# A change to a kernel

A Trainium2 kernel in Tile for eight cores. Each change is traced through the code before it is run; then its result is given, and at the end why.

## The inputs

From the reference program:

~~~python
D_MODEL = 2048
BATCH = 1
SEQ = 256
DEPTH = 1
SCONV_DIM = D_MODEL // 2
CONV_K = 3
POOL_DIM = D_MODEL // 2
POOL_WINDOWS = (2, 4, 8, 16)
POOL_GROUPS = len(POOL_WINDOWS)
POOL_GROUP_DIM = POOL_DIM // POOL_GROUPS
ATT_HEADS = 8
HEAD_DIM = 128
ATT_DIM = ATT_HEADS * HEAD_DIM
MOBA_BLOCK = 256
MOBA_TOPK = 3
QUERY_CHUNK = 32
N_BRANCH = 3
IN_DIM = 3 * SCONV_DIM + POOL_DIM + 3 * ATT_DIM + N_BRANCH * D_MODEL
D_FF = 5632
RMS_EPS = 1e-6
kernel_name = 'hybrid_conv_pool_moba_macaron'
_drawn_inputs = setup_float32
def setup_float32(seed: int = 0) -> dict:
    key = jax.random.key(0)
    ks = jax.random.split(key, 20)
    f32 = jnp.float32
    def w(k, shape, fan_in):
        return jax.random.normal(k, shape, f32) * (fan_in ** -0.5)
    def gain(k, shape, noise):
        return 1.0 + noise * jax.random.normal(k, shape, f32)
    L = DEPTH
    return {
        'x': jax.random.normal(ks[0], (BATCH, SEQ, D_MODEL), f32),
        'ffn1_norm': gain(ks[1], (L, D_MODEL), 0.05),
        'ffn1_w_in': w(ks[2], (L, D_MODEL, 2 * D_FF), D_MODEL),
        'ffn1_w_out': w(ks[3], (L, D_FF, D_MODEL), D_FF),
        'mix_norm': gain(ks[4], (L, D_MODEL), 0.05),
        'mix_w_in': w(ks[5], (L, D_MODEL, IN_DIM), D_MODEL),
        'conv_w': w(ks[6], (L, CONV_K, SCONV_DIM), CONV_K),
        'conv_w_out': w(ks[7], (L, SCONV_DIM, D_MODEL), SCONV_DIM),
        'pool_w': w(ks[8], (L, POOL_GROUPS, POOL_GROUP_DIM, POOL_GROUP_DIM), POOL_GROUP_DIM),
        'pool_scale': gain(ks[9], (L, POOL_DIM), 0.1),
        'pool_w_out': w(ks[10], (L, POOL_DIM, D_MODEL), POOL_DIM),
        'attn_w_out': w(ks[11], (L, ATT_DIM, D_MODEL), ATT_DIM),
        'mix_w_out': w(ks[12], (L, D_MODEL, D_MODEL), D_MODEL),
        'ffn2_norm': gain(ks[13], (L, D_MODEL), 0.05),
        'ffn2_w_in': w(ks[14], (L, D_MODEL, 2 * D_FF), D_MODEL),
        'ffn2_w_out': w(ks[15], (L, D_FF, D_MODEL), D_FF),
        'final_norm': gain(ks[16], (D_MODEL,), 0.05),
    }
def setup_float32(seed=0):
    import zlib
    import numpy as np
    out = dict(_drawn_inputs(seed))
    spreads = {}
    factors = {'ffn2_norm': 3.404}
    for name, (base, spread) in spreads.items():
        noise = np.random.default_rng([zlib.crc32(name.encode()), seed]).standard_normal(out[name].shape)
        drawn = base * np.exp(spread * noise) if base else spread * noise
        out[name] = __import__('jax').numpy.asarray(drawn.astype(out[name].dtype))
    for name, factor in factors.items():
        out[name] = (out[name] * factor).astype(out[name].dtype)
    return out
def setup_inputs():
    return {k: jnp.asarray(v).astype(jnp.bfloat16) for k, v in setup_float32(0).items()}
~~~

## The kernel

This version passes the check below.

~~~python
import numpy as np
import ml_dtypes
import concourse.bass as bass
from concourse import mybir
from concourse.masks import make_identity
BF = mybir.dt.bfloat16
F32 = mybir.dt.float32
I32 = mybir.dt.int32
ACT = mybir.ActivationFunctionType
ALU = mybir.AluOpType
AX = mybir.AxisListType
ALL8 = ("core_a", "core_b", "hbm")
GROUPS = [list(range(8))]
EPS = 1e-6
WINDOW = 2.5
WINDOW_FIRST = 3.0
WINDOW_LAST = 2.1
WINDOW_D2 = 2.3
def input_shard_spec():
    return {
        "ffn1_w_out": (None, ALL8, None),
        "ffn2_w_out": (None, None, ALL8),
        "final_norm": (ALL8,),
        "mix_w_out": (None, ALL8, None),
        "conv_w": (None, None, ("core_a", "core_b")),
        "conv_w_out": (None, None, ALL8),
        "pool_w_out": (None, None, ALL8),
        "attn_w_out": (None, None, ALL8),
        "pool_w": (None, ("core_a", "core_b"), None, "hbm"),
        "pool_scale": (None, ALL8),
    }
def _tables():
    q = np.arange(128)
    db = (q[:, None] + 128) - np.arange(256)[None, :]
    dist = np.where(db >= 0, -db, -1e30).astype(np.float32)
    bb = np.zeros((8, 128, 640), np.float32)
    inv = np.zeros((8, 24), np.float32)
    for r in range(8):
        bb[r, :, :256] = dist
        w = (2, 4, 8, 16)[r // 2]
        cnt = np.minimum(np.arange(256) + 1, w).astype(np.float32)
        inv[r, :17] = 1.0 / cnt[:17]
        for g in range(2):
            slope = 2.0 ** -(r // 2 * 2 + g + 1)
            inv[r, 17 + g] = 128.0 ** -0.5 / slope
            inv[r, 19 + g] = slope
        inv[r, 21 + r % 2] = 1.0
        s = q[:, None]
        win = ((s <= q[None, :]) & (s > q[None, :] - w)).astype(np.float32)
        for h in range(2):
            bb[r, :, 256 + 128 * h:384 + 128 * h] = win - np.eye(128) * cnt[None, 128 * h:128 * h + 128]
        bb[r, :, 512:] = ((s - 128) > q[None, :] - w).astype(np.float32)
    bb = bb.astype(ml_dtypes.bfloat16)
    return bb, inv
def _pos(k):
    return 8 * (k % 2) + k // 2
def _tile_at(pos):
    return 2 * (pos % 8) + pos // 8
def kernel(tc, ins, outs):
    nc = tc.nc
    x = ins["x"]
    out = outs[0]
    bb_np, inv_np = _tables()
    bb_d = nc.inline_tensor(bb_np, name="bbtab")
    inv_d = nc.inline_tensor(inv_np, name="invtab")
    with (
        tc.sbuf_pool(name="wpool", bufs=1) as wp,
        tc.sbuf_pool(name="cpool", bufs=1) as cp,
        tc.sbuf_pool(name="apool", bufs=2) as ap,
        tc.sbuf_pool(name="spool", bufs=2) as sp,
        tc.psum_pool(name="psum", bufs=8) as pp,
    ):
        def bank(shape=(128, 512), dt=F32):
            return pp.tile(list(shape), dt, name="pb", tag="pb")
        xt = [wp.tile([128, 2048], BF, name="xtok%d" % h, tag=t) for h, t in enumerate(("w_pool_w_out", "w_g"))]
        vecs = cp.tile([128, 128], BF, name="vecs")
        vec0 = cp.tile([16, 128], BF, name="vec0")
        epst = cp.tile([128, 1], F32, name="epst")
        ones = cp.tile([128, 128], BF, name="ones")
        ident = cp.tile([128, 128], BF, name="ident")
        nc.vector.memset(ones[:], 1.0 / 2048)
        nc.vector.memset(epst[:], EPS)
        nc.vector.memset(vecs[:], 0.0)
        make_identity(nc, ident[:])
        for h in range(2):
            if h == 1:
                nc.sync.dma_start(out=vec0[:], in_=ins["ffn1_norm"][0, :].rearrange("(t p) -> t p", p=128))
            for j in range(2):
                (nc.sync, nc.scalar)[j].dma_start(out=xt[h][:, j * 1024:(j + 1) * 1024], in_=x[0, h * 128:(h + 1) * 128, j * 1024:(j + 1) * 1024])
        pid = nc.sync.partition_id()
        for i, n in enumerate(("mix_norm", "ffn2_norm")):
            nc.gpsimd.dma_start(out=vecs[16 * i:16 * i + 16, :], in_=ins[n][0, :].rearrange("(t p) -> t p", p=128))
        for g in range(2):
            nc.gpsimd.dma_start(out=vecs[64 + 3 * g:67 + 3 * g, :], in_=ins["conv_w"][0, :, 128 * g:128 * g + 128])
        nc.gpsimd.dma_start(out=vecs[70:71, :], in_=ins["pool_scale"][:, :])
        wq = []
        window = [WINDOW_FIRST]
        def wdma(out, in_, us):
            d = nc.sync.dma_start(out=out, in_=in_)
            flight = 0.0
            for p, c in reversed(wq):
                flight += c
                if flight > window[0]:
                    tc.add_manual_dep(d.ins, p.ins.name, mybir.DependencyInfo(mybir.DependencyClass.Sync, mybir.DependencyReason.DATA), reason="bounded prefetch")
                    break
            wq.append((d, us))
        def load_u(name, n):
            w = ins[name]
            wu = wp.tile([128, 16, 1408], BF, name="wu", tag="wu")
            def piece(k0, k1, c0, c1, s):
                wdma(wu[:, k0:k1, 704 * s + c0:704 * s + c1],
                     w[0, 128 * k0:128 * k1, bass.ds(pid * 704 + 5632 * s + c0, c1 - c0)].rearrange("(k p) c -> p k c", p=128),
                     (k1 - k0) * (c1 - c0) / 1290)
            for kk in range(0, 16, n):
                if n == 2 and kk == 8:
                    window[0] = WINDOW_LAST
                for k in (0, 2) if n == 4 and kk == 0 else (kk,):
                    m = 2 if kk == 0 else n
                    piece(k, k + m, 0, 384, 0)
                    piece(k, k + m, 0, 320, 1)
            for kk in range(0, 16, n):
                piece(kk, kk + n, 384, 704, 0)
            for kk in range(0, 16, n):
                piece(kk, kk + n, 320, 704, 1)
            return wu
        wd = wp.tile([128, 6, 2048], BF, name="wd", tag="wd")
        nc.vector.memset(wd[0:64, 5, :], 0.0)
        def load_d(name):
            w, d = ins[name], wd
            for j in range(4):
                c = slice(512 * j, 512 * j + 512)
                for k0, k1 in ((0, 2), (2, 4), (4, 5)):
                    wdma(d[:, k0:k1, c], w[0, 64 + 128 * k0:64 + 128 * k1, c].rearrange("(k p) c -> p k c", p=128), 0.4 * (k1 - k0))
                wdma(d[64:128, 5, c], w[0, 0:64, c], 0.2)
        wu = load_u("ffn1_w_in", 4)
        load_d("ffn1_w_out")
        window[0] = WINDOW
        mw = ins["mix_w_in"]
        def load_p(tile_ap, col, n=4):
            for k in range(0, 16, n):
                wdma(tile_ap[:, k:k + n, :], mw[0, 128 * k:128 * (k + n), bass.ds(col, 256)].rearrange("(k p) c -> p k c", p=128), 0.2 * n)
        w_r = [wp.tile([128, 16, 256], BF, name="w_r%d" % i) for i in range(3)]
        w_p = wp.tile([128, 16, 256], BF, name="w_p")
        pair = pid // 2
        role = pid % 2
        w_pw = wp.tile([128, 2, 128], BF, name="w_pw")
        load_p(w_r[0], role * 4096 + pair * 256, 4)
        xo = ap.tile([32, 2048], BF, name="xo", tag="send")
        wdma(xo[0:16, :], x[0, bass.ds(pid * 16, 16), :], 0.2)
        wdma(xo[16:32, :], x[0, bass.ds(pid * 16 + 128, 16), :], 0.2)
        load_p(w_r[1], role * 4096 + pair * 256 + 1024, 2)
        load_p(w_r[2], role * 4096 + pair * 256 + 2048, 2)
        load_p(w_p, pair * 256 + 3072, 2)
        wdma(w_pw[:], ins["pool_w"][0, 0, :, :].rearrange("(k p) c -> p k c", p=128), 0.36)
        bb = cp.tile([128, 640], BF, name="bb")
        wdma(bb[:], bb_d[bass.ds(pid, 1), :, :].rearrange("o p f -> (o p) f"), 0.5)
        inv = cp.tile([128, 24], F32, name="inv")
        wdma(inv[:], inv_d[bass.ds(pid, 1), :].to_broadcast([128, 24]), 0.1)
        w_g, w_bo, w_mo = [], [], []
        def load_d2():
            t = wp.tile([128, 44, 256], BF, name="wd2", tag="wd")
            w = ins["ffn2_w_out"][0].rearrange("(r q) c -> q r c", q=704)
            def tail():
                for r in range(8):
                    wdma(t[16 * r:16 * r + 16, 40:44, :], ins["ffn2_w_out"][0, 704 * r:704 * r + 64, :].rearrange("(c p) f -> p c f", p=16), 0.1)
            for k in range(5):
                if k == 2:
                    tail()
                dst = t[:, 0:16, :].rearrange("p (r k) c -> p r k c", k=2)[:, :, k, :] if k < 2 else t[:, 16:40, :].rearrange("p (r k) c -> p r k c", k=3)[:, :, k - 2, :]
                for r in range(0, 8, 2):
                    wdma(dst[:, r:r + 2, :], w[64 + 128 * k:192 + 128 * k, r:r + 2, :], 0.4)
            return t
        def load_gates():
            g = wp.tile([128, 3, 16, 256], BF, name="wg", tag="w_g")
            for i in range(3):
                w_g.append(g[:, i])
                load_p(w_g[i], pid * 256 + 7168 + 2048 * i)
            for n in ("conv_w_out", "pool_w_out", "attn_w_out"):
                t = wp.tile([128, 8, 256], BF, name="wo_" + n, tag="w_" + n)
                for k in range(0, 8, 4):
                    wdma(t[:, k:k + 4, :], ins[n][0, 128 * k:128 * k + 512, :].rearrange("(k p) c -> p k c", p=128), 0.8)
                w_bo.append(t)
        def load_mo():
            t = wp.tile([128, 2, 2048], BF, name="wmo", tag="w_mo")
            for k in range(2):
                for j in range(2):
                    c = slice(1024 * j, 1024 * j + 1024)
                    wdma(t[:, k, c], ins["mix_w_out"][0, 128 * k:128 * k + 128, c], 0.8)
            w_mo.append(t)
        actT = []
        for h in range(2):
            t = cp.tile([128, 6, 128], BF, name="act%d" % h)
            nc.vector.memset(t[0:64, 5, :], 0.0)
            actT.append(t)
        gv = cp.tile([128, 128], F32, name="gv")
        g0 = cp.tile([128, 16], F32, name="g0")
        G = [g0[:], gv[:, 0:16], gv[:, 16:32]]
        hx = [wp.tile([128, 16, 128], BF, name="hx%d" % h, tag=t) for h, t in enumerate(("w_conv_w_out", "w_attn_w_out"))]
        def load_gains():
            p = bank((128, 128), BF)
            nc.tensor.transpose(p[:], vecs[:], ident[:])
            nc.vector.tensor_copy(gv[:, 0:32].rearrange("p (i b a) -> p i b a", b=2, a=8), p[:, 0:32].rearrange("p (i a b) -> p i b a", b=2, a=8))
            nc.vector.tensor_copy(gv[:, 64:71], p[:, 64:71])
        warm = cp.tile([128, 1], F32, name="warm")
        def sqrt_table():
            nc.scalar.activation(warm[:], epst[:], ACT.Sqrt)
        def warm_up():
            sqrt_table()
            p = bank((128, 128))
            for i in range(25):
                nc.tensor.matmul(p[:], ones[:], ones[:], start=True, stop=True)
        def first_gain():
            p = bank((128, 16), BF)
            nc.tensor.transpose(p[:], vec0[:], ident[0:16, 0:16])
            nc.vector.tensor_copy(g0[:], p[:])
        def x_stats(h):
            junk = ap.tile([128, 2048], BF, name="junk", tag="send")
            ssq = sp.tile([128, 2], F32, name="ssq")
            for j in range(2):
                c = slice(1024 * j, 1024 * j + 1024)
                nc.scalar.activation(junk[:, c], xt[h][:, c], ACT.Square, accum_out=ssq[:, j:j + 1])
            return ssq
        def x_rstd(ssq, name):
            ms = sp.tile([128, 1], F32, name="ms")
            nc.vector.tensor_reduce(out=ms[:], in_=ssq[:], op=ALU.add, axis=AX.X)
            nc.scalar.activation(ms[:], ms[:], ACT.Sqrt, bias=epst[:], scale=1.0 / 2048)
            rs = sp.tile([128, 1], F32, name="rs")
            nc.vector.reciprocal(rs[:], ms[:])
            nc.vector.tensor_scalar(out=rs[:], in0=rs[:], scalar1=2048.0, scalar2=None, op0=ALU.mult)
            dg = sp.tile([128, 2, 128], BF, name=name, bufs=1)
            nc.vector.tensor_scalar(out=dg[:, 0, :], in0=ident[:], scalar1=rs[:], scalar2=None, op0=ALU.mult)
            nc.vector.scalar_tensor_tensor(out=dg[:, 1, :], in0=ident[:], scalar=rs[:], in1=dg[:, 0, :], op0=ALU.mult, op1=ALU.subtract)
            return dg
        def x_spread(bc, h, dg):
            p = bank((128, 128))
            for j in range(2):
                nc.tensor.matmul(p[:], ones[:], dg[:, j, :], start=j == 0, stop=j == 1)
            nc.vector.tensor_copy(bc[:, h, :], p[:])
        def xpose(h):
            pts = [bank((128, 8, 128), BF) for j in range(2)]
            for kk in range(16):
                nc.tensor.transpose(pts[kk // 8][:, kk % 8, :], xt[h][:, kk * 128:kk * 128 + 128], ident[:])
            return pts
        def x_evict(h, pts, q):
            j, k0 = q // 2, q % 2 * 4
            nc.vector.tensor_tensor(out=hx[h][:, 4 * q:4 * q + 4, :], in0=pts[j][:, k0:k0 + 4, :], in1=G[0][:, 4 * q:4 * q + 4].unsqueeze(2).to_broadcast([128, 4, 128]), op=ALU.mult)
        res = [cp.tile([128, 16, 16], F32, name="res%d" % h) for h in range(2)]
        def load_res():
            po = bank((128, 16, 32), BF)
            for k in range(16):
                nc.tensor.transpose(po[:, _pos(k), :], xo[:, k * 128:k * 128 + 128], ident[0:32, 0:32])
            for h in range(2):
                nc.vector.tensor_copy(res[h][:], po[:, :, 16 * h:16 * h + 16])
        def hk_x(ht):
            return lambda k: ht[:, k, :]
        def hk_g(ht):
            return lambda k: ht[:, :, _pos(k), :]
        def mm_up(wu, ps, cols, hk, ks):
            for i, c in enumerate(cols):
                for k in ks:
                    nc.tensor.matmul(ps[:, i, :], wu[:, k, c:c + 128], hk(k), start=k == 0 and i == 0, stop=k == 15 and i == len(cols) - 1)
        CA0 = (0, 128, 256)
        CB0 = (768, 896)
        CA1 = (384, 512, 640)
        CB1 = (1024, 1152, 1280)
        def glu0(h, sil, pa, pb, after=None):
            nc.scalar.activation(sil[0:64, 0:3, :], pa[64:128, 0:3, :], ACT.Silu)
            nc.scalar.activation(sil[64:128, 0:2, :], pa[0:64, 1:3, :], ACT.Silu)
            nc.scalar.activation(sil[64:128, 5, :], pa[0:64, 0, :], ACT.Silu)
            if after is not None:
                after()
            nc.vector.tensor_tensor(out=actT[h][:, 0:2, :], in0=sil[:, 0:2, :], in1=pb[:, 0:2, :], op=ALU.mult)
        def scaled(bch, t, n):
            nc.vector.tensor_tensor(out=t, in0=t, in1=bch.unsqueeze(1).to_broadcast([128, n, 128]), op=ALU.mult)
        def first_up0(wu, hks, bc, between):
            sils = [new_sil() for h in range(2)]
            pas = [bank((128, 4, 128)) for h in range(2)]
            pbs = [bank((128, 4, 128)) for h in range(2)]
            for k0, k1 in ((0, 2), (2, 4), (4, 8), (8, 12), (12, 16)):
                for cols, banks in ((CA0, pas), (CB0, pbs)):
                    for h in range(2):
                        mm_up(wu, banks[h], cols, hks[h], range(k0, k1))
                if k1 == 12:
                    between()
            for h in range(2):
                scaled(bc[:, h, :], pas[h][:, 0:3, :], 3)
                glu0(h, sils[h], pas[h], pbs[h], lambda: scaled(bc[:, h, :], sils[h][:, 0:2, :], 2))
            return sils
        def first_up1a(wu, hk, h, sil, bch):
            pa = bank((128, 4, 128))
            mm_up(wu, pa, CA1, hk, range(16))
            scaled(bch, pa[:, 0:3, :], 3)
            nc.scalar.activation(sil[0:64, 3:5, :], pa[64:128, 0:2, :], ACT.Silu)
            nc.scalar.activation(sil[64:128, 2:5, :], pa[0:64, 0:3, :], ACT.Silu)
            nc.vector.tensor_tensor(out=actT[h][64:128, 5, :], in0=sil[64:128, 5, :], in1=pa[64:128, 2, :], op=ALU.mult)
            scaled(bch, sil[:, 2:5, :], 3)
        def first_up1b(wu, hk, h, sil):
            pb = bank((128, 4, 128))
            mm_up(wu, pb, CB1, hk, range(16))
            nc.vector.tensor_tensor(out=actT[h][:, 2:5, :], in0=sil[:, 2:5, :], in1=pb[:, 0:3, :], op=ALU.mult)
        def new_sil():
            return sp.tile([128, 6, 128], BF, name="sil", tag="sil")
        def up0(wu, hks, order, between=None, after=None):
            sils = {h: new_sil() for h in hks}
            pas = {h: bank((128, 4, 128)) for h in hks}
            pbs = {h: bank((128, 4, 128)) for h in hks}
            for h, k0, k1 in order:
                if h < 0:
                    between()
                    continue
                ks = range(k0, k1)
                mm_up(wu, pas[h], CA0, hks[h], ks)
                mm_up(wu, pbs[h], CB0, hks[h], ks)
            for h in hks:
                glu0(h, sils[h], pas[h], pbs[h], after)
            return sils
        def up1(wu, hk, h, sil, mid=None, part=None, early=None):
            pa, k0 = part or (bank((128, 4, 128)), 0)
            if early is not None:
                mm_up(wu, pa, CA1, hk, range(k0, 9))
                early()
                k0 = 9
            mm_up(wu, pa, CA1, hk, range(k0, 16))
            nc.scalar.activation(sil[0:64, 3:5, :], pa[64:128, 0:2, :], ACT.Silu)
            nc.scalar.activation(sil[64:128, 2:5, :], pa[0:64, 0:3, :], ACT.Silu)
            if part is not None:
                sqrt_table()
            if mid is not None:
                mid()
            nc.vector.tensor_tensor(out=actT[h][64:128, 5, :], in0=sil[64:128, 5, :], in1=pa[64:128, 2, :], op=ALU.mult)
            pb = bank((128, 4, 128))
            mm_up(wu, pb, CB1, hk, range(16))
            nc.vector.tensor_tensor(out=actT[h][:, 2:5, :], in0=sil[:, 2:5, :], in1=pb[:, 0:3, :], op=ALU.mult)
        def down(w, nk, rhs, engs="bbbb", mid=None):
            snd = ap.tile([128, 8, 16, 16], BF, name="snd", tag="send")
            for n in range(4):
                if mid is not None and n in mid:
                    mid[n]()
                ps = bank((128, 4, 128))
                kg = ((0, 1, 5), (2, 3, 4)) if nk == 6 else (range(nk),)
                last = kg[-1][-1]
                for ks in kg:
                    if mid is not None and ks[0] == 2 and (n, 1) in mid:
                        mid[n, 1]()
                    for c in range(4):
                        ct = 4 * n + 2 * (c % 2) + c // 2
                        for k in ks:
                            nc.tensor.matmul(ps[:, c, :], w[:, k, ct * 128:ct * 128 + 128], rhs(k), start=k == 0 and c == 0, stop=k == last and c == 3)
                for b in range(2):
                    dst = snd[:, :, 8 * b + 2 * n:8 * b + 2 * n + 2, :].rearrange("p s c t -> p c s t")
                    src = ps[:, 2 * b:2 * b + 2, :].rearrange("p c (s t) -> p c s t", t=16)
                    if engs[n] == "a" or (engs[n] == "b" and b == 0):
                        nc.scalar.copy(dst, src)
                    else:
                        nc.vector.tensor_copy(dst, src)
            return snd
        def down_halves(w, rhs, at, mid):
            snd = ap.tile([128, 8, 16, 16], BF, name="snd", tag="send")
            pss = [bank((128, 4, 128)) for n in range(4)]
            for i, ks in enumerate(((0, 1, 5), (2, 3, 4))):
                for n in range(4):
                    if (i, n) == (0, at):
                        mid()
                    for c in range(4):
                        ct = 4 * n + 2 * (c % 2) + c // 2
                        for k in ks:
                            nc.tensor.matmul(pss[n][:, c, :], w[:, k, ct * 128:ct * 128 + 128], rhs(k), start=k == 0 and c == 0, stop=k == 4 and c == 3)
                    if i == 1:
                        for b in range(2):
                            dst, src = snd[:, :, 8 * b + 2 * n:8 * b + 2 * n + 2, :].rearrange("p s c t -> p c s t"), pss[n][:, 2 * b:2 * b + 2, :].rearrange("p c (s t) -> p c s t", t=16)
                            if n == 3 and b == 1:
                                nc.vector.tensor_copy(dst, src)
                            else:
                                nc.scalar.copy(dst, src)
            return snd
        def reduce_scatter(cc, snd, rcv):
            sem = cc.free.pop(0)
            n = cc.remote_dma_broadcast_einops(rcv[:], snd[:].rearrange("p s c t -> p s (c t)"), remote_sem=sem, rearrange="R p S f -> S p R f")
            cc.wait_inc(sem, n, acquire=[rcv[:]])
            return rcv
        def all_gather(cc, src, rcv):
            sem = cc.free.pop(0)
            n = cc.remote_dma_broadcast_einops(rcv[:], src, remote_sem=sem, repeat="R p f -> S p R f")
            cc.wait_inc(sem, n, acquire=[rcv[:]])
            return rcv
        def exchange(outs_, sems, stream):
            return tc.collective(replica_groups=GROUPS, shared_outs=[t[:] for t in outs_], sems=sems, stream=stream)
        def rsqrt(ps, w):
            v = sp.tile([128, w], F32, name="nv")
            nc.vector.tensor_scalar(out=v[:], in0=ps[:], scalar1=EPS, scalar2=None, op0=ALU.add)
            i = sp.tile([128, w], I32, name="ni")
            nc.vector.tensor_scalar(out=i[:], in0=v[:].bitcast(I32), scalar1=1, scalar2=None, op0=ALU.logical_shift_right)
            nc.vector.tensor_scalar(out=i[:], in0=i[:], scalar1=-1.0, scalar2=float(0x5F3759DF), op0=ALU.mult, op1=ALU.add)
            y = i[:].bitcast(F32)
            for n in range(2):
                t = sp.tile([128, w], F32, name="nt%d" % n)
                y2 = sp.tile([128, w], F32, name="ny%d" % n)
                nc.vector.tensor_tensor(out=t[:], in0=y, in1=y, op=ALU.mult)
                nc.vector.scalar_tensor_tensor(out=t[:], in0=t[:], scalar=-0.5, in1=v[:], op0=ALU.mult, op1=ALU.mult)
                nc.vector.scalar_tensor_tensor(out=y2[:], in0=t[:], scalar=1.5, in1=y, op0=ALU.add, op1=ALU.mult)
                y = y2[:]
            return y2
        def fold1(rcv, h, scale, g):
            fold1a(rcv)
            return fold1b(rcv, h, scale, g)
        def fold1a(rcv):
            nc.vector.tensor_tensor(out=rcv[:, 0:4, :], in0=rcv[:, 0:4, :], in1=rcv[:, 4:8, :], op=ALU.add)
            nc.vector.tensor_tensor(out=rcv[:, 0:2, :], in0=rcv[:, 0:2, :], in1=rcv[:, 2:4, :], op=ALU.add)
        def fold1b(rcv, h, scale, g):
            r2 = res[h][:].rearrange("p c t -> p (c t)")
            for j in range(2):
                nc.vector.scalar_tensor_tensor(out=r2, in0=rcv[:, j, :], scalar=scale, in1=r2, op0=ALU.mult, op1=ALU.add)
            sq = sp.tile([128, 16, 16], BF, name="sq", bufs=1)
            nc.scalar.activation(sq[:], res[h][:], ACT.Square)
            gx = sp.tile([128, 16, 16], F32, name="gx", bufs=1)
            nc.vector.tensor_tensor(out=gx[:], in0=res[h][:], in1=g.unsqueeze(2).to_broadcast([128, 16, 16]), op=ALU.mult)
            return sq, gx
        def fold2(sqgx, fast=False):
            sq, gx = sqgx
            pq = bank((128, 16, 16))
            nc.tensor.matmul(pq[:], ones[:], sq[:], start=True, stop=True)
            ps = sp.tile([128, 16], F32, name="ssq16", bufs=1)
            nc.vector.tensor_reduce(out=ps[:], in_=pq[:].rearrange("p c t -> p t c"), op=ALU.add, axis=AX.X)
            if fast:
                rt = sp.tile([128, 16], F32, name="rt16")
                nc.scalar.activation(rt[:], ps[:], ACT.Sqrt, bias=epst[:])
                rstd = sp.tile([128, 16], F32, name="rr16")
                nc.vector.reciprocal(rstd[:], rt[:])
            else:
                rstd = rsqrt(ps, 16)
            hs = sp.tile([128, 16, 16], BF, name="hs", bufs=1)
            nc.vector.tensor_tensor(out=hs[:], in0=gx[:], in1=rstd[:].unsqueeze(1).to_broadcast([128, 16, 16]), op=ALU.mult)
            return hs
        def gather_h(cc, hs, ht):
            all_gather(cc, hs[:].rearrange("p c t -> p (c t)"), ht)
            return ht[:].rearrange("p r (c t) -> p r c t", t=16)
        bands = bb[:, 256:512]
        band_prev = bb[:, 512:640]
        kT = cp.tile([128, 2, 256], BF, name="kT")
        vt = cp.tile([128, 2, 2, 128], BF, name="vt")
        pt = cp.tile([128, 2, 256], BF, name="pt")
        ut = cp.tile([128, 2, 258], F32, name="ut")
        nc.vector.memset(ut[:, :, 0:2], 0.0)
        pscale = gv[:, 70:71]
        is_conv, is_att = inv[:, 21:22], inv[:, 22:23]
        def mm16(ps, w, c0, hk):
            for k in range(16):
                nc.tensor.matmul(ps, w[:, k, c0:c0 + 128], hk(k), start=k == 0, stop=k == 15)
        class Mix:
            def __init__(self, h, ht):
                self.h = h
                self.hk = hk_g(ht)
                self.tok = slice(128 * h, 128 * h + 128)
                self.br = sp.tile([128, 3, 128], BF, name="br", tag="brs")
                self.kw = 128 * (h + 1)
            def proj(self, w, mid=None):
                ps = bank((128, 2, 128))
                for c in range(2):
                    if c == 1 and mid is not None:
                        mid()
                    mm16(ps[:, c, :], w, 128 * c, self.hk)
                return ps
            def q(self, mid=None):
                self.p0 = self.proj(w_r[0], mid)
                self.qT = sp.tile([128, 2, 128], BF, name="qT", bufs=1)
                nc.scalar.copy(self.qT[:], self.p0[:])
            def k(self, mid=None):
                self.p1 = self.proj(w_r[1], mid)
                nc.scalar.copy(kT[:, :, self.tok], self.p1[:])
            def vx(self, after=None):
                self.p2 = self.proj(w_r[2])
                if after is not None:
                    self.pps = bank((128, 2, 128))
                    for k in range(16):
                        if k == 6:
                            after()
                        nc.tensor.matmul(self.pps[:, 0, :], w_p[:, k, 0:128], self.hk(k), start=k == 0, stop=k == 15)
                acs = sp.tile([128, 2, 128], F32, name="acs", tag="cv", bufs=1)
                nc.scalar.activation(acs[:], self.p1[:], ACT.Copy, scale=is_conv)
                self.vs = sp.tile([128, 2, 128], BF, name="vs", bufs=1)
                nc.scalar.activation(self.vs[:], self.p2[:], ACT.Copy, scale=is_att)
                o = 128 * self.h
                nc.vector.tensor_tensor(out=ut[:, :, o + 2:o + 130], in0=acs[:], in1=self.p2[:], op=ALU.mult)
            def pp(self, started=False):
                if started:
                    ps = self.pps
                    mm16(ps[:, 1, :], w_p, 128, self.hk)
                else:
                    ps = self.proj(w_p)
                self.ps_ = sp.tile([128, 2, 128], BF, name="pps", bufs=1)
                nc.scalar.copy(self.ps_[:], ps[:])
            def scores(self):
                kw, h = self.kw, self.h
                pS = bank((128, 2, 256))
                for g in range(2):
                    nc.tensor.matmul(pS[:, g, 0:kw], self.qT[:, g, :], kT[:, g, 0:kw], start=True, stop=True)
                dist = bb[:, 128:256] if h == 0 else bb[:, 0:256]
                s = sp.tile([128, 2, 256], F32, name="sc", bufs=1)
                mx = sp.tile([128, 2], F32, name="mx")
                self.den = sp.tile([128, 2], F32, name="den")
                self.P = sp.tile([128, 2, 256], BF, name="P", bufs=1)
                for g in range(2):
                    nc.vector.scalar_tensor_tensor(out=s[:, g, 0:kw], in0=pS[:, g, 0:kw], scalar=inv[:, 17 + g:18 + g], in1=dist, op0=ALU.mult, op1=ALU.add)
                nc.vector.tensor_reduce(out=mx[:], in_=s[:, :, 0:kw], op=ALU.max, axis=AX.X, negate=True)
                nc.vector.tensor_tensor(out=mx[:], in0=mx[:], in1=inv[:, 19:21], op=ALU.mult)
                for g in range(2):
                    nc.scalar.activation(self.P[:, g, 0:kw], s[:, g, 0:kw], ACT.Exp, bias=mx[:, g:g + 1], scale=inv[:, 19 + g:20 + g], accum_out=self.den[:, g:g + 1])
            def softmax(self):
                kw = self.kw
                nc.vector.reciprocal(self.den[:], self.den[:])
                for g in range(2):
                    nc.vector.tensor_scalar(out=self.P[:, g, 0:kw], in0=self.P[:, g, 0:kw], scalar1=self.den[:, g:g + 1], scalar2=None, op0=ALU.mult)
            def vp_t(self):
                ps = bank((128, 4, 128), BF)
                for c in range(2):
                    nc.tensor.transpose(ps[:, c, :], self.vs[:, c, :], ident[:])
                for c in range(2):
                    nc.tensor.transpose(ps[:, 2 + c, :], self.ps_[:, c, :], ident[:])
                nc.scalar.copy(vt[:, self.h, :, :], ps[:, 0:2, :])
                nc.scalar.copy(pt[:, self.h, :], ps[:, 2:4, :].rearrange("p c t -> p (c t)"))
            def conv(self):
                o = 128 * self.h
                cv = sp.tile([128, 2, 128], F32, name="cv", bufs=1)
                for g in range(2):
                    cw = gv[:, 64 + 3 * g:67 + 3 * g]
                    if self.h == 0:
                        nc.vector.tensor_scalar(out=cv[:, g, :], in0=ut[:, g, o:o + 128], scalar1=cw[:, 0:1], scalar2=None, op0=ALU.mult)
                    else:
                        nc.scalar.activation(cv[:, g, :], ut[:, g, o:o + 128], ACT.Copy, scale=cw[:, 0:1])
                    for t in (1, 2):
                        nc.vector.scalar_tensor_tensor(out=cv[:, g, :], in0=ut[:, g, o + t:o + t + 128], scalar=cw[:, t:t + 1], in1=cv[:, g, :], op0=ALU.mult, op1=ALU.add)
                nc.vector.tensor_tensor(out=cv[:], in0=cv[:], in1=self.p0[:], op=ALU.mult)
                self.cv = cv
            def p_t(self):
                h = self.h
                pT = bank((128, 2, 2, 128), BF)
                for g in range(2):
                    for j in range(h + 1):
                        nc.tensor.transpose(pT[:, g, j, :], self.P[:, g, 128 * j:128 * j + 128], ident[:])
                self.PT = sp.tile([128, 2, 2, 128], BF, name="PT", bufs=1)
                nc.vector.tensor_copy(self.PT[:, :, 0:h + 1, :], pT[:, :, 0:h + 1, :])
            def pool_band(self):
                h = self.h
                pD = bank((128, 2, 128))
                for c in range(2):
                    cs = slice(128 * c, 128 * c + 128)
                    nc.tensor.matmul(pD[:, c, :], pt[:, h, cs], bands[:, self.tok], start=True, stop=h == 0)
                    if h == 1:
                        nc.tensor.matmul(pD[:, c, :], pt[:, 0, cs], band_prev, start=False, stop=True)
                self.dT = sp.tile([128, 2, 128], BF, name="dT", tag="qT", bufs=1)
                n = 16 if h == 0 else 0
                nc.vector.tensor_scalar(out=self.dT[:, :, n:], in0=pD[:, :, n:], scalar1=inv[:, 16:17], scalar2=None, op0=ALU.mult)
                if n:
                    nc.vector.tensor_tensor(out=self.dT[:, :, 0:n], in0=pD[:, :, 0:n], in1=inv[:, 0:n].unsqueeze(1).to_broadcast([128, 2, n]), op=ALU.mult)
            def pv(self):
                h = self.h
                pO = bank((128, 2, 128))
                for g in range(2):
                    for j in range(h + 1):
                        nc.tensor.matmul(pO[:, g, :], vt[:, j, g, :], self.PT[:, g, j, :], start=j == 0, stop=j == h)
                nc.vector.tensor_tensor(out=self.br[:, 0:2, :], in0=self.cv[:], in1=pO[:], op=ALU.add)
            def pool_out(self):
                pY = bank((128, 128))
                for c in range(2):
                    nc.tensor.matmul(pY[:], w_pw[:, c, :], self.dT[:, c, :], start=c == 0, stop=c == 1)
                nc.scalar.activation(self.br[:, 2, :], pY[:], ACT.Copy, scale=pscale)
            def gather(self, cc, bra):
                all_gather(cc, self.br[:].rearrange("p b t -> p (b t)"), bra)
                self.bra = bra[:].rearrange("p r (b t) -> p r b t", t=128)
            def gate_init(self):
                self.gt = sp.tile([128, 3, 2, 128], BF, name="gt", tag="sil")
            def gate(self, i, mid=None, at=(1, 0)):
                ps = bank((128, 2, 128))
                for c in range(2):
                    for k in range(16):
                        if mid is not None and (c, k) == at:
                            mid()
                        nc.tensor.matmul(ps[:, c, :], w_g[i][:, k, c * 128:c * 128 + 128], self.hk(k), start=k == 0, stop=k == 15)
                return ps
            def gate_part(self, i, ps, ks):
                for c in range(2):
                    for k in ks:
                        nc.tensor.matmul(ps[:, c, :], w_g[i][:, k, c * 128:c * 128 + 128], self.hk(k), start=c == 0 and k == 0, stop=c == 1 and k == 15)
            def gate_act(self, i, ps):
                nc.scalar.activation(self.gt[:, i, :, :], ps[:], ACT.Tanh, scale=0.5)
            def branch(self, i, split=False):
                banks = [bank((128, 2, 128)) for c in range(2 if split else 1)]
                if i == 0:
                    self.tmp = [sp.tile([128, 2, 128], F32, name="tmp%d" % j, bufs=1) for j in range(2)]
                    self.mg = sp.tile([128, 2, 128], BF, name="mg", bufs=1)
                dst = self.tmp[0] if i == 0 else self.tmp[1]
                o = self.tmp[0] if i == 1 else self.mg
                def combine(c, ps):
                    nc.vector.scalar_tensor_tensor(out=dst[:, c, :], in0=self.gt[:, i, c, :], scalar=1.0, in1=ps[:, c, :], op0=ALU.add, op1=ALU.mult)
                    if i > 0:
                        nc.vector.tensor_tensor(out=o[:, c, :], in0=self.tmp[0][:, c, :], in1=self.tmp[1][:, c, :], op=ALU.add)
                for c in range(2):
                    for k in range(8):
                        r, b = ((k // 2 * 2, k % 2), (k, 2), (k // 2 * 2 + 1, k % 2))[i]
                        nc.tensor.matmul(banks[c % len(banks)][:, c, :], w_bo[i][:, k, c * 128:c * 128 + 128], self.bra[:, r, b, :], start=k == 0, stop=k == 7)
                    if split:
                        combine(slice(c, c + 1), banks[c])
                if not split:
                    combine(slice(0, 2), banks[0])
            def out(self, engs="bbbb", mid=None):
                return down(w_mo[0], 2, lambda k: self.mg[:, k, :], engs, mid)
            def out_k(self, engs="aava"):
                snd = ap.tile([128, 8, 16, 16], BF, name="snd", tag="send")
                pss = [bank((128, 4, 128)) for j in range(4)]
                for k in range(2):
                    for j in range(4):
                        for c in range(4):
                            ct = _tile_at(4 * j + c)
                            nc.tensor.matmul(pss[j][:, c, :], w_mo[0][:, k, ct * 128:ct * 128 + 128], self.mg[:, k, :], start=k == 0 and c == 0, stop=k == 1 and c == 3)
                        if k == 1:
                            dst = snd[:, :, 4 * j:4 * j + 4, :].rearrange("p s c t -> p c s t")
                            src = pss[j][:].rearrange("p c (s t) -> p c s t", t=16)
                            if engs[j] == "a":
                                nc.scalar.copy(dst, src)
                            else:
                                nc.vector.tensor_copy(dst, src)
                return snd
        def load_final():
            gn = sp.tile([128, 256], BF, name="gn", tag="P", bufs=1)
            nc.sync.dma_start(out=gn[:], in_=ins["final_norm"][:].unsqueeze(0).to_broadcast([128, 256]))
            return gn
        def push(cc, dst, src, pattern="R p f -> S p R f", **kw):
            sem = cc.free.pop(0)
            n = cc.remote_dma_broadcast_einops(dst, src, remote_sem=sem, repeat=pattern, **kw)
            cc.wait_inc(sem, n, acquire=[dst])
        def share_res(cc, h, dst):
            r = res[h][:].rearrange("p (b s) t -> p b s t", b=2)
            hl = ap.tile([128, 4, 8, 16], BF, name="hl", tag="send")
            nc.vector.tensor_scalar(out=hl[:, 0:2], in0=r, scalar1=2.0, scalar2=None, op0=ALU.mult)
            nc.vector.scalar_tensor_tensor(out=hl[:, 2:4], in0=r, scalar=2.0, in1=hl[:, 0:2], op0=ALU.mult, op1=ALU.subtract)
            sem = cc.free.pop(0)
            n = cc.remote_dma_broadcast_einops(dst, hl[:], remote_sem=sem, rearrange="R p a S t -> S p a R t")
            cc.wait_inc(sem, n, acquire=[dst])
        def share_lo(cc, h, dst):
            push(cc, dst[:, 0:16, :].rearrange("p (r k) t -> p r k t", k=2), actT[h][:, 0:2, :], "R p k t -> S p R k t")
        def share_hi(cc, h, dst):
            push(cc, dst[:, 40:44, :], actT[h][64:128, 5, :], "R (c p) t -> S (R p) c t", sizes={"c": 4, "p": 16})
            push(cc, dst[:, 16:40, :].rearrange("p (r k) t -> p r k t", k=3), actT[h][:, 2:5, :], "R p k t -> S p R k t")
        def down_cols(cc, w, acts, resg, ot, ssg, gn, before=None):
            zg = sp.tile([128, 256], BF, name="zg", tag="hs", bufs=1)
            jz = sp.tile([128, 256], BF, name="jz", tag="sq", bufs=1)
            ss = sp.tile([128, 2], F32, name="ssz")
            parts = [(0, 192), (192, 256)]
            pss = [bank((128, c1 - c0)) for c0, c1 in parts]
            for u in range(4):
                b = u % 2
                lhs = resg[:, u].rearrange("p r t -> p (r t)")
                if b == 0:
                    nc.tensor.matmul(pss[0][:, 0:128], lhs, ident[:], start=u == 0, stop=False)
                else:
                    nc.tensor.matmul(pss[0][:, 128:192], lhs, ident[:, 0:64], start=False, stop=False)
                    nc.tensor.matmul(pss[1][:], lhs, ident[:, 64:128], start=u == 1, stop=False)
            order = [*range(16), *range(40, 44), *range(16, 40)]
            if before is not None:
                before()
            for b, (c0, c1) in enumerate(parts):
                for k in order:
                    nc.tensor.matmul(pss[b][:], acts[:, k, :], w[:, k, c0:c1], start=False, stop=k == 39)
                nc.scalar.activation(jz[:, c0:c1], pss[b][:], ACT.Square, scale=0.5, accum_out=ss[:, b:b + 1])
                nc.vector.scalar_tensor_tensor(out=zg[:, c0:c1], in0=pss[b][:], scalar=0.5, in1=gn[:, c0:c1], op0=ALU.mult, op1=ALU.mult)
                if b == 1:
                    push(cc, ssg, ss[:])
                push(cc, ot[:, :, c0:c1], zg[:, c0:c1])
            return ssg
        def finish_rows(h, ot, ssg):
            ms = sp.tile([128, 1], F32, name="ms")
            nc.vector.tensor_reduce(out=ms[:], in_=ssg.rearrange("p r b -> p (r b)"), op=ALU.add, axis=AX.X)
            rt = sp.tile([128, 1], F32, name="rt")
            nc.scalar.activation(rt[:], ms[:], ACT.Sqrt, bias=epst[:], scale=1.0 / 2048)
            rstd = sp.tile([128, 1], F32, name="rr")
            nc.vector.reciprocal(rstd[:], rt[:])
            for j, (r0, r1) in enumerate(((0, 2), (2, 5), (5, 8))):
                src = ot[:, r0:r1].rearrange("p r f -> p (r f)")
                if j == 2:
                    nc.scalar.activation(src, src, ACT.Copy, scale=rstd[:])
                else:
                    nc.vector.tensor_scalar(out=src, in0=src, scalar1=rstd[:], scalar2=None, op0=ALU.mult)
                (nc.sync, nc.sync, nc.scalar)[j].dma_start(out=out[0, 128 * h:128 * h + 128, 256 * r0:256 * r1], in_=src)
        eng = mybir.EngineType
        with tc.manual_schedule(engines={eng.PE, eng.DVE, eng.Activation}):
            def act(h):
                return lambda k: actT[h][:, k, :]
            ONE = lambda h: [(h, 0, 16)]
            box = {}
            def early(key, fn):
                def run():
                    box[key] = fn()
                return run
            rcv1 = [ap.tile([128, 8, 256], BF, name="rcvA", tag="rcv", bufs=1), wp.tile([128, 8, 256], BF, name="rcvB", tag="w_mo")]
            hb1 = [ap.tile([128, 8, 256], BF, name="hg%d" % h, tag="h") for h in range(2)]
            bra = [ap.tile([128, 8, 384], BF, name="bra%d" % h, tag="br") for h in range(2)]
            with exchange([*rcv1, *hb1, bra[0]], 5, "first") as cc:
                cc.free = list(cc.sems)
                fx = [hk_x(hx[0]), hk_x(hx[1])]
                warm_up()
                ssq0 = x_stats(0)
                pts0 = xpose(0)
                first_gain()
                x_evict(0, pts0, 0)
                ssq1 = x_stats(1)
                pts1 = xpose(1)
                x_evict(1, pts1, 0)
                x_evict(0, pts0, 1)
                x_evict(1, pts1, 1)
                x_evict(0, pts0, 2)
                x_evict(1, pts1, 2)
                dg = [x_rstd(ssq0, "vs"), x_rstd(ssq1, "pps")]
                x_evict(0, pts0, 3)
                x_evict(1, pts1, 3)
                bc = sp.tile([128, 2, 128], F32, name="tmp0", bufs=1)
                def spread():
                    for h, q in enumerate(dg):
                        x_spread(bc, h, q)
                sils = first_up0(wu, fx, bc, spread)
                first_up1a(wu, fx[0], 0, sils[0], bc[:, 0, :])
                first_up1a(wu, fx[1], 1, sils[1], bc[:, 1, :])
                sqrt_table()
                first_up1b(wu, fx[0], 0, sils[0])
                ra = reduce_scatter(cc, down(wd, 6, act(0)), rcv1[0])
                load_gains()
                pb1 = bank((128, 4, 128))
                mm_up(wu, pb1, CB1, fx[1], range(11))
                load_res()
                mm_up(wu, pb1, CB1, fx[1], range(11, 16))
                f = fold1(ra, 0, 0.5, G[1])
                nc.vector.tensor_tensor(out=actT[1][:, 2:5, :], in0=sils[1][:, 2:5, :], in1=pb1[:, 0:3, :], op=ALU.mult)
                snd = down_halves(wd, act(1), 3, early("h", lambda: gather_h(cc, fold2(f, True), hb1[0])))
                h0 = box["h"]
                rb = reduce_scatter(cc, snd, rcv1[1])
                load_gates()
                A = Mix(0, h0)
                A.q()
                A.k()
                f = fold1(rb, 1, 0.5, G[1])
                load_mo()
                wu2 = load_u("ffn2_w_in", 2)
                f1 = f
                A.vx(early("h", lambda: gather_h(cc, fold2(f1, True), hb1[1])))
                A.pp(True)
                h1 = box["h"]
                A.scores()
                A.gate_init()
                A.gate_act(0, A.gate(0))
                A.vp_t()
                A.conv()
                A.softmax()
                pg1 = bank((128, 2, 128))
                A.gate_part(1, pg1, range(4))
                A.pool_band()
                B = Mix(1, h1)
                B.q()
                A.p_t()
                def heads_a():
                    A.pool_out()
                    A.pv()
                B.k(heads_a)
                A.gather(cc, bra[0])
                B.vx()
                A.gate_part(1, pg1, range(4, 16))
                A.gate_act(1, pg1)
                B.conv()
                A.gate_act(2, A.gate(2))
                B.scores()
                A.branch(0)
                A.branch(1)
                A.branch(2)
                B.softmax()
                B.pp()
            late = [wp.tile([128, 2, 2048], BF, name="late%d" % i, tag=t) for i, t in enumerate(("w_r0", "w_r1", "w_r2", "w_p"))]
            rcvA2 = ap.tile([128, 8, 256], BF, name="rcvA2", tag="rcv", bufs=1)
            rcv2 = [rcvA2[:], late[0][:, 0, :].rearrange("p (r f) -> p r f", r=8)]
            hb2 = [late[i][:, 1, :].rearrange("p (r f) -> p r f", r=8) for i in range(2)]
            with tc.collective(replica_groups=GROUPS, shared_outs=[bra[1][:], *rcv2, *hb2], sems=5, stream="second") as cc:
                cc.free = list(cc.sems)
                ra = reduce_scatter(cc, A.out(mid={2: B.vp_t}), rcv2[0])
                B.p_t()
                B.gate_init()
                B.pool_band()
                def pooled():
                    B.pv()
                    B.pool_out()
                    B.gather(cc, bra[1])
                B.gate_act(0, B.gate(0, pooled))
                g1 = B.gate(1)
                sqrt_table()
                f = fold1(ra, 0, 0.5, G[2])
                g2 = B.gate(2, early("h", lambda: gather_h(cc, fold2(f, True), hb2[0])), (0, 14))
                B.gate_act(1, g1)
                B.gate_act(2, g2)
                h0 = box["h"]
                B.branch(0)
                B.branch(1)
                B.branch(2, True)
                gn = load_final()
                window[0] = WINDOW_D2
                wd2 = load_d2()
                hk = hk_g(h0)
                def fold_b():
                    sqrt_table()
                    box["f"] = fold1(box["rb"], 1, 0.5, G[2])
                sils = up0(wu2, {0: hk}, [(0, 0, 2), (-1, 0, 0), (0, 2, 16)], early("rb", lambda: reduce_scatter(cc, B.out_k(), rcv2[1])), fold_b)
                up1(wu2, hk, 0, sils[0], early=early("h", lambda: gather_h(cc, fold2(box["f"], True), hb2[1])))
                h1 = box["h"]
            actg = wp.tile([128, 2, 44, 128], BF, name="actg", tag="w_g")
            actg = [actg[:, h] for h in range(2)]
            ots = [t.rearrange("p (r f) -> p r f", r=8) for t in (late[2][:, 0, :], late[2][:, 1, :])]
            resg = [late[3][:, 1, 512 * h:512 * h + 512].rearrange("p (a r t) -> p a r t", a=4, r=8) for h in range(2)]
            ssg = [late[3][:, 1, 1024 + 32 * h:1056 + 32 * h].bitcast(F32).rearrange("p (r b) -> p r b", b=2) for h in range(2)]
            with tc.collective(replica_groups=GROUPS, shared_outs=[*actg, *resg, *ots, *ssg], sems=15, stream="third") as cc:
                cc.free = list(cc.sems)
                share_lo(cc, 0, actg[0])
                share_hi(cc, 0, actg[0])
                for h in range(2):
                    share_res(cc, h, resg[h])
                hk = hk_g(h1)
                sils = up0(wu2, {1: hk}, ONE(1))
                share_lo(cc, 1, actg[1])
                up1(wu2, hk, 1, sils[1])
                share_hi(cc, 1, actg[1])
                sqrt_table()
                down_cols(cc, wd2, actg[0], resg[0], ots[0], ssg[0], gn)
                down_cols(cc, wd2, actg[1], resg[1], ots[1], ssg[1], gn, lambda: finish_rows(0, ots[0], ssg[0]))
                finish_rows(1, ots[1], ssg[1])
~~~

## The check

Each version is built for the chip and then run in the instruction-level simulator with its race detector on. The run must end, and the outputs must be finite and agree with the reference within bounds. A version can fail by a data race, a semaphore race, a deadlock, NaN or inf, wrong values, a read of memory that it has not written, or a refusal by the build. The simulator fills memory that was never written with NaN and refuses most reads of bytes that still belong to an earlier tile. Tile gives a tile its slot at its first write; tiles of one tag take their slots in the order in which the code first writes them, while other ready work may be reordered; a deadlock over slots is found when the kernel is built. The race detector takes semaphore waits and drains, with what follows from them, as order. Queue order serves between TensorE's matmuls and transposes, except in the row-tile case below; on another engine it does not order a compute instruction's write after an earlier compute instruction's read, whatever the distance. It also counts as data races, when nothing orders them, two engines on one PSUM bank and 32-partition quadrant, reads included; two matmuls from different row tiles of one tiling mode into one bank and quadrant; and two Pool instructions in which different Q7 cores both read or both write the same 16 partitions, the cores being counted from each operand's start partition. A wait on an engine's compute instruction covers its earlier compute instructions. Most reads of SBUF or PSUM bytes last written under another tensor's name are refused, padding included.

## Change 1, to the kernel above

~~~diff
--- before.py
+++ after.py
@@ -751,9 +751,9 @@
                 A.softmax()
                 pg1 = bank((128, 2, 128))
                 A.gate_part(1, pg1, range(4))
-                A.pool_band()
                 B = Mix(1, h1)
                 B.q()
+                A.pool_band()
                 A.p_t()
                 def heads_a():
                     A.pool_out()
@@ -803,7 +803,7 @@
                 def fold_b():
                     sqrt_table()
                     box["f"] = fold1(box["rb"], 1, 0.5, G[2])
-                sils = up0(wu2, {0: hk}, [(0, 0, 2), (-1, 0, 0), (0, 2, 16)], early("rb", lambda: reduce_scatter(cc, B.out_k(), rcv2[1])), fold_b)
+                sils = up0(wu2, {0: hk}, [(0, 0, 3), (-1, 0, 0), (0, 3, 16)], early("rb", lambda: reduce_scatter(cc, B.out_k(), rcv2[1])), fold_b)
                 up1(wu2, hk, 0, sils[0], early=early("h", lambda: gather_h(cc, fold2(box["f"], True), hb2[1])))
                 h1 = box["h"]
             actg = wp.tile([128, 2, 44, 128], BF, name="actg", tag="w_g")
~~~

### Trace

1. Hunk one moves `A.pool_band()` from before `B = Mix(1, h1)` and `B.q()` to after them, just before `A.p_t()`. It touches one "pb" bank (pD), tile dT of tag "qT" with bufs=1, and reads `pt`, `bands`, `inv`. Hunk two alters the order list of `up0`: the first k-group becomes 0..2 and the rest 3..15; it touches the banks pas[0] and pbs[0] and the place of `between()`.

2. Tag "qT", bufs=1. `self.qT = sp.tile([128, 2, 128], BF, name="qT", bufs=1)` has no tag, so its tag is either the name or the variable; `dT` is declared with `name="dT", tag="qT", bufs=1`, so the two are meant to share one slot. Before the change, first writes on that tag ran: A.qT (A.q), A.dT (A.pool_band), B.qT (B.q), B.dT (B.pool_band). After it: A.qT, B.qT, A.dT, B.dT.

3. Readers of each tile. A.qT is read in `A.scores()`, before either place. B.qT is written in `B.q()` and read in `B.scores()`, which stands after `B.vx()`, `B.conv()` and `A.gate(2)`. A.dT is written in `A.pool_band()` and read in `A.pool_out()`, which runs inside `heads_a` in `B.k(heads_a)`.

4. Question: can A.dT get its slot after the change? The slot holds B.qT from the ScalarE copy in `B.q()`. B.qT is released only after its last reader, the score matmuls of `B.scores()`. A.dT's first write, a VectorE `tensor_scalar`, must wait for that release.

5. Follow the wait under `tc.manual_schedule(engines={eng.PE, eng.DVE, eng.Activation})`, where PE, DVE and Activation keep code order. On PE the code order is B.q matmuls, pool_band matmuls, p_t transposes, first half of B.k, pool_out matmuls (read A.dT), pv, rest of B.k, B.vx, gates, then B.scores matmuls. On DVE it is the dT write, PT copy, and so on. The dT write waits for B.scores' PE matmuls; those stand on PE behind pool_out's matmuls, which read dT. That is a cycle. Even DVE alone closes it: B.conv and others wait behind the dT write.

6. Could the tag of B.qT differ from "qT"? The tile call passes `name="qT"` without tag. Elsewhere the code pairs `tag="sq"` with `name="sq"`, `tag="P"` with `self.P`, `name="P"`, `tag="cv"` with `name="cv"`, `tag="w_r0"` with `wp.tile(..., name="w_r%d" % i)` in a list comprehension, where no variable name could give it. So the default tag is the name, and qT shares the slot with dT.

7. Could the allocator give the slot in another order, dT before B.qT? Tiles of one tag are first written in code order, and the code now writes B.qT first. Activation order also places B.q's copy ahead of later work. No freedom is left, since bufs=1 gives a single slot.

8. Other effects of hunk one. Bank tag "pb" has eight slots; pD is taken after B.p0's bank instead of before. Around it pg1, A.p0 (read by A.conv already), B.p0 (kept until B.conv) and pD are live, well inside eight. `pt[:, 0, :]` was written by A.vp_t earlier, and B.vp_t writes only `pt[:, 1, :]`, so the data read is unchanged.

9. Hunk two. `for h, k0, k1 in order` yields (0,0,3), then h=-1 calling `between()`, then (0,3,16). k runs 0,1,2 then 3..15, each once. In `mm_up` start falls on k=0, i=0, and stop on k=15 with the last column: once per bank. pas[0] and pbs[0] stay open over `between()`, as with 2; out_k takes four more banks, six in all, the same number as before. The extra k=2 reads `wu2[:, 2, ...]`, loaded by the piece for kk=2, and hk(2), position `_pos(2)`=1 in h0, written by the gather. out_k's place moves by five matmuls only; nothing in the k=2 matmuls depends on out_k. This place closes.

10. Weighing: hunk two is harmless. Hunk one makes A.dT wait for B.qT's slot, which frees after B.scores, while B.scores sits on PE behind pool_out, which reads A.dT. The cycle is there on every schedule, so the forecast is a deadlock over slots found when the kernel is built.

Verdict before the run: it deadlocks (chance of passing: 3 in 100).

### Result

The version deadlocked.

~~~text
concourse.bass_interp.DeadlockException: Deadlock detected!
Tile late1_1606 (needed by I-1611, InstRemoteDMABroadcastHostgenTriggerAnt from kernel.py::778) is waiting for a slot of tag 'w_r1' of pool 'wpool' (bufs=1); all of that tag's slots are held by w_r1_173.
Tile dT_1338 (needed by I-1339, InstTensorScalarPtr from kernel.py::552) is waiting for a slot of tag 'qT' of pool 'spool' (bufs=1); all of that tag's slots are held by qT_1333.
If the tiles on a line above must be live at the same time, raise bufs= for their tag or give some of them another tag.
Core 0, ins I-1340, InstTensorTensor from kernel.py::554 deadlocked waiting for instruction I-1339, InstTensorScalarPtr from kernel.py::552 to start in instruction I-1340
Core 0, ins I-1345, InstTensorCopy from kernel.py::541 deadlocked waiting for instruction I-1340, InstTensorTensor from kernel.py::554 to start in instruction I-1345
Core 0, ins I-1364, InstMatmult from kernel.py::565 deadlocked waiting for instruction I-1340, InstTensorTensor from kernel.py::554 to complete in instruction I-1364
Core 0, ins I-1364, InstMatmult from kernel.py::565 deadlocked waiting for instruction I-1339, InstTensorScalarPtr from kernel.py::552 to complete in instruction I-1364
Core 0, ins I-1365, InstMatmult from kernel.py::565 deadlocked waiting for instruction I-1340, InstTensorTensor from kernel.py::554 to complete in instruction I-1365
Core 0, ins I-1365, InstMatmult from kernel.py::565 deadlocked waiting for instruction I-1339, InstTensorScalarPtr from kernel.py::552 to complete in instruction I-1365
Core 0, ins I-1365, InstMatmult from kernel.py::565 deadlocked waiting for instruction I-1364, InstMatmult from kernel.py::565 to start in instruction I-1365
Core 0, ins I-1366, InstActivation from kernel.py::566 deadlocked waiting for instruction I-1365, InstMatmult from kernel.py::565 to complete in instruction I-1366
[cut]
~~~

## Trying a fix

Steps 2 to 5 found it: dT_1338, needed by I-1339, waits for tag 'qT', held by qT_1333. The late1_1606 line, on w_r1_173, follows, since B.k stalls too. dT needs a slot free before B.scores; tag "mg" gives one without added space.

~~~diff
--- before.py
+++ after.py
@@ -548,5 +548,5 @@
                     if h == 1:
                         nc.tensor.matmul(pD[:, c, :], pt[:, 0, cs], band_prev, start=False, stop=True)
-                self.dT = sp.tile([128, 2, 128], BF, name="dT", tag="qT", bufs=1)
+                self.dT = sp.tile([128, 2, 128], BF, name="dT", tag="mg", bufs=1)
                 n = 16 if h == 0 else 0
                 nc.vector.tensor_scalar(out=self.dT[:, :, n:], in0=pD[:, :, n:], scalar1=inv[:, 16:17], scalar2=None, op0=ALU.mult)
~~~

First writes on tag "mg" now run A.dT, A.mg, B.dT, B.mg. A.pool_out precedes A.branch(2), A.out's matmuls precede B.pool_band, and B.pool_out precedes B.branch(2), so each wait points backwards. Both tiles take 512 bytes per partition, so the space total stays. B.qT then waits only for A.scores. The risk left is a second fault in the moved bank use or in hunk two; the live banks number at most seven there, so it weighs little. Chance of passing: 92 in 100.

The patched version passed the check.

The run confirms that moving dT to tag "mg" cures the slot fault, with both moves of the change kept and no bytes added; the patched version was not run on a chip. The waits between dT and mg that the shared slot brings already follow the code order. The run covers hunk two only together with the rest, so it is not proven alone. No other printed place needs mending.

## Why change 1 failed

Tile's slot rule decides the case: tiles of one tag are first written in code order, and with one slot each waits for the last use of the tile before it. `manual_schedule` then fixes which work on PE stands ahead of that last use.

Before the change A.dT was first written ahead of B.qT. The slot went to A.dT, and `A.pool_out()` freed it without needing B.qT.

On a chip. The build stops while the instructions are being ordered, so no program exists and nothing reaches a chip.

The trace in hindsight. The trace reached the real cause; steps 4 and 5 decided it.

Step 5 has one sentence with a wrong ground: "Even DVE alone closes it: B.conv and others wait behind the dT write". B.qT is released by the PE matmuls of `B.scores()`, and these do not need `B.conv`. The PE order closes it. So does ScalarE's order: the activation in `A.pool_out()`, which needs dT through pY, stands ahead of the copy to `kT` in `B.k`, which the score matmuls read. What VectorE adds is the PT copy behind the dT write: the matmuls of `A.pv()` need it, and they too stand on PE ahead of `B.scores()`. `B.conv` is not what holds the score matmuls.

The message settles step 6, whose default tag was inferred from other calls. Step 9 recounts correctly, with 3 + 2 = 5 matmuls for k=2 and 2 + 4 = 6 banks, and the patched version passed with hunk two in it.

To carry over. When a call that first writes a tile is moved past another first write of the same single-slot tag, list the new order of first writes and the last reader of each tile. Check that no engine kept in code order places that last reader behind work that needs the waiting tile.
